# A change to a kernel

A Trainium2 kernel in raw Bass. Each change is traced through the code before it is run; then its result is given, and at the end why.

## The inputs

From the reference program:

~~~python
D_MODEL = 1024
BATCH = 1
SEQ = 1024
DEPTH = 2
DEC_BATCH = 8
DEC_SEQ = 4
PAST_LEN = 1024
PAGE_SIZE = 128
N_META = 16
N_A_LAYERS = (DEPTH + 1) // 2
N_C_LAYERS = DEPTH // 2
W_A = D_MODEL // 2
H_A = 8
DH_A = W_A // H_A
Q_BLOCK = 128
SB_BIAS_INIT = -6.0
W_B = D_MODEL // 2
POOL_WINDOWS = (2, 4, 8, 16)
POOL_GROUPS = len(POOL_WINDOWS)
POOL_GC = W_B // POOL_GROUPS
POOL_MAX = max(POOL_WINDOWS)
INNER_C = 2 * D_MODEL
H_C = 4
DH_C = INNER_C // H_C
CONV_W = 4
CHUNK = 128
EPS = 1e-6
F32 = jnp.float32
kernel_name = 'hybrid_stickbreak_pool_mlstm_decoder_step'
~~~

The reference program's inputs, by name, type and shape:

~~~text
x_prompt: float32 [1, 1024, 1024]
x_sample: float32 [8, 4, 1024]
cache_sb_k: float32 [1, 80, 128, 8, 64]
cache_sb_v: float32 [1, 80, 128, 8, 64]
page_table: int32 [8, 8]
state_pool: float32 [1, 8, 15, 512]
state_C: float32 [1, 8, 4, 512, 512]
state_n: float32 [1, 8, 4, 512]
state_m: float32 [1, 8, 4]
state_conv: float32 [1, 8, 3, 2048]
meta_tokens: float32 [16, 1024]
norm_g: float32 [2, 1024]
final_norm_g: float32 [1024]
w_in_a: float32 [1, 1024, 3072]
w_out_a: float32 [1, 1024, 1024]
sb_bias: float32 [1, 8]
w_pool: float32 [1, 4, 128, 128]
pool_scale: float32 [1, 512]
w_in_c: float32 [1, 1024, 4104]
b_gate_c: float32 [1, 8]
conv_w: float32 [1, 4, 2048]
conv_b: float32 [1, 2048]
w_q: float32 [1, 4, 512, 512]
w_k: float32 [1, 4, 512, 512]
w_v: float32 [1, 4, 512, 512]
skip_c: float32 [1, 2048]
outnorm_g: float32 [1, 2048]
w_out_c: float32 [1, 2048, 1024]
~~~

## The kernel

This version passes the check below. Parts that the changes do not touch are left out, as marked.

~~~python
from contextlib import ExitStack
import concourse.bass as bass
import numpy as np
from concourse import mybir
F32 = mybir.dt.float32
F32R = mybir.dt.float32r
I32 = mybir.dt.int32
BF16 = mybir.dt.bfloat16
ALU = mybir.AluOpType
ACT = mybir.ActivationFunctionType
P = 128
D = 1024
# ... lines 13 to 23 left out
NT = SEQ // P
# ... lines 25 to 34 left out
HC = 4
DH = 512
KH = DH // P
# ... lines 38 to 48 left out
C_ID, C_STRICT, C_CAUSAL, C_META, C_OWN8, C_DEC, C_OWN, C_NSUM, C_RCNT, C_ONE, C_FOLD = 0, 128, 256, 384, 512, 544, 608, 616, 624, 688, 689
# ... lines 50 to 52 left out
def constant_table():
    c = np.zeros((P, C_W), np.float32)
    r = np.arange(P)
    c[:, C_ID:C_ID + P] = np.eye(P)
# ... lines 57 to 86 left out
def chain(eng, sem):
    n = [0]
    def link(ins):
        n[0] += 1
        ins.then_inc(sem, 1)
        eng.wait_ge(sem, n[0])
# ... lines 93 to 101 left out
    def sb(self, name, shape, dt=F32):
        self.place[name] = -(-self.nc.sbuf_base // 32) * 32
        return self.ctx.enter_context(self.nc.sbuf_tensor(f"{self.stage}_{name}", shape, dt))
# ... lines 105 to 111 left out
    def sem(self, name):
        self.sems.append(self.nc.alloc_semaphore(name=f"{self.stage}_{name}"))
        return self.sems[-1]
# ... lines 115 to 137 left out
def norm0_stage(nc, d, const, half, vcol, wcol, bias, biasN, prefT, table, x, work, x_in, w, w_in, xh, xl):
    with ExitStack() as ctx:
# ... lines 140 to 146 left out
        ps = s.ps("ps", [P, 3, BANK])
# ... lines 148 to 181 left out
        def _(pe):
            def turn_constants():
                pe.wait_ge(landed, 16 * n_loads)
                pe.transpose(ps[:, 0, 0:V_ROWS], vrow[:, :], const[0:V_ROWS, C_ID:C_ID + V_ROWS])
                pe.transpose(ps[:, 1, 0:112], wrow[:, :], const[0:112, C_ID:C_ID + 112])
                for g in range(4):
                    last = pe.transpose(ps[:, 2, 120 * g:120 * (g + 1)], prow[:, P * g:P * (g + 1)], const[0:120, C_ID:C_ID + 120])
                last.then_inc(turned, 1)
            pe.wait_ge(const_in, 16)
            for i in range(NT + 1):
# ... lines 192 to 197 left out
                for k in range(KD):
                    last = pe.transpose(tp[:, i % 2, k // 4, P * (k % 4):P * (k % 4) + rows], xn[0:rows, i % 2, P * k:P * (k + 1)],
                                        const[0:rows, C_ID:C_ID + rows])
# ... lines 201 to 230 left out
        def _(dve):
# ... lines 232 to 259 left out
            def save_constants():
                dve.wait_ge(turned, 1)
                dve.tensor_copy(half[:, :], const[:, C_ID:C_CAUSAL])
# ... lines 263 to 278 left out
def even_input(nc, d, const, vcol, prefT, xh, xl, mixT, qT, kT, v, kt, qS, kS, last_rows, pool_bufs, w, w_in, kt_out, v_out):
    u, win, wp, un, edge = pool_bufs
    with ExitStack() as ctx:
# ... lines 282 to 284 left out
        ps = s.ps("ps", [P, 8, BANK])
# ... lines 286 to 337 left out
        def _(pe):
# ... lines 339 to 367 left out
            def turn_rows(g):
                pe.wait_ge(saved, tile_of("u", g) + 1)
                pe.transpose(ps[0:PRE, 6, P * g:P * (g + 1)], u[:, g % 2, PROMPT:PROMPT + PRE], const[:, C_ID:C_ID + P])
                pe.transpose(ps[0:NS, 7, P * g:P * (g + 1)], un[:, g % 2, :], const[:, C_ID:C_ID + P]).then_inc(rows_full, 1)
# ... lines 372 to 376 left out
            def turn_keys(p, g):
# ... lines 378 to 380 left out
                for i in groups_of_keys(g):
                    rows = P if i < NT else R8
                    last = pe.transpose(ps[0:rows, side(r), P * (i % 4):P * (i % 4 + 1)], tok(kT[:, p, :], i), const[:, C_ID:C_ID + P])
# ... lines 384 to 535 left out
def attention_steps(nc, d, const, half, biasB, biasN, biasR, biasR_in, mixT, qT, kT, v, kt_out, v_out, table, kp, k_in, vp0, v_in0):
# ... lines 537 to 542 left out
    with ExitStack() as ctx:
# ... lines 544 to 547 left out
        ps = s.ps("ps", [P, 8, BANK])
# ... lines 549 to 575 left out
        def _(pe):
# ... lines 577 to 598 left out
            def turn(n):
# ... lines 600 to 603 left out
                for m in range(turns[t]):
# ... lines 605 to 607 left out
                    for i, b in enumerate(blocks[4 * m:4 * m + 4]):
                        c0, c1 = (0, META) if b == NT else (META + P * b, META + P * (b + 1))
                        last = pe.transpose(ps[0:c1 - c0, 4 + r % NG, P * i:P * i + rows], pos[0:rows, n % PN, c0:c1], const[0:rows, C_ID:C_ID + rows])
# ... lines 611 to 713 left out
def load_pages(eng, table, cache, b, j0, n, dst, sem):
    for j in range(n):
        page = eng.value_load(table[0:1, PAGES * b + j0 + j:PAGES * b + j0 + j + 1], min_val=0, max_val=cache.shape[0] - 1)
        eng.dma_start(dst[:, j, :], cache[bass.ds(page, 1)].rearrange("o p c -> (o p) c")).then_inc(sem, 16)
def decode_attention(nc, d, const, biasR, biasR_in, mixT, qS, kS, v, table, kp, k_in, vp, v_in, wo_in):
# ... lines 719 to 722 left out
    with ExitStack() as ctx:
# ... lines 724 to 733 left out
        ps = s.ps("ps", [P, 8, BANK])
# ... lines 735 to 759 left out
        def _(pe):
            def turn_page(u, pg):
# ... lines 762 to 766 left out
                for c in range(PAIRS):
                    last = pe.transpose(ps[:, 4 + n % 2, P * c:P * (c + 1)], kp[:, u % KS, pg, P * c:P * (c + 1)], const[:, C_ID:C_ID + P])
# ... lines 769 to 786 left out
            def turn_weights(g):
                pe.wait_ge(a_done, g + 1)
                for m in range(3):
# ... lines 790 to 792 left out
                    if m < 2:
                        for j in range(4):
                            last = pe.transpose(by_sequence(ps[:, 6, P * j:P * (j + 1)]), a[:, P * (4 * m + j):P * (4 * m + j + 1)], const[:, C_ID:C_ID + P])
                    else:
                        last = pe.transpose(by_sequence(ps[0:NS, 6, 0:P]), a[:, PAST:LK], const[:, C_ID:C_ID + P])
# ... lines 798 to 813 left out
            def turn_output(g):
# ... lines 815 to 817 left out
                for c in range(PAIRS):
                    last = pe.transpose(ps[:, 3, P * c:P * (c + 1)], oS[:, P * c:P * (c + 1)], const[:, C_ID:C_ID + P])
# ... lines 820 to 930 left out
_OUTS = {
# ... lines 932 to 936 left out
    "out_n_p": (1, 1, HC, DH), "out_n_s": (1, B, HC, DH),
# ... lines 938 to 940 left out
_RETURNS = ("out_yp", "out_ys", "out_kp", "out_vp", "out_ks", "out_vs", "out_pool_p", "out_pool_s", "out_C_p", "out_C_s",
            "out_n_p", "out_n_s", "out_m_p", "out_m_s", "out_conv_p", "out_conv_s")
# ... lines 943 to 950 left out
def load_gates(nc, sp, d, w, w_in):
    win = d["w_in_c"].rearrange("l (k p) c -> p (l k) c", p=P)
    with nc.allow_non_contiguous_dma(reason="gate weights are a few words per row"):
# ... lines 954 to 962 left out
def norm1_stage(nc, d, const, mixT, mixl, woh, xh, xl, h_dram, w, w_in, wo_a, wo_at, wo_in):
    XS = 4
    with ExitStack() as ctx:
# ... lines 966 to 1020 left out
        def _(pe):
# ... lines 1022 to 1040 left out
            def turn(i):
# ... lines 1042 to 1045 left out
                for k in range(KD):
                    last = pe.transpose(tp[:, i % 2, k // 4, P * (k % 4):P * (k % 4) + rows], xn[0:rows, i % 2, P * k:P * (k + 1)],
                                        const[0:rows, C_ID:C_ID + rows])
# ... lines 1049 to 1155 left out
def odd_input(nc, d, const, wcol, low, rest, mid, xh, xl, cols, metaw, decay8, gate_dram, x_dram, ca_dram, a_dram, b_dram, w, w_in, xr, hw, first):
# ... lines 1157 to 1159 left out
    with ExitStack() as ctx:
# ... lines 1161 to 1175 left out
        ps = s.ps("ps", [P, 8, BANK])
# ... lines 1177 to 1192 left out
        def _(sp):
            with nc.allow_non_contiguous_dma(reason="gate weights, biases and states are a few words per row"):
# ... lines 1195 to 1242 left out
        def _(pe):
# ... lines 1244 to 1260 left out
            def turn_prefixes():
                pe.wait_ge(rows_out, 16)
                for j in range(KI):
                    last = pe.transpose(ps[:, 6, B * CP * j:B * CP * (j + 1)], crow[0:B * CP, P * j:P * (j + 1)], const[0:B * CP, C_ID:C_ID + B * CP])
                last.then_inc(pre_full, 1)
            def turn_rows(m):
# ... lines 1267 to 1272 left out
                last = pe.transpose(ps[0:n, 6, P * (m % 4):P * (m % 4 + 1)], xc[:, m, :], const[:, C_ID:C_ID + P])
                if m % 4 == 3:
                    last.then_inc(row_full, 1)
            def turn_gates():
                pe.wait_ge(exp_s, 1)
                for i in range(NT + 1):
                    rows, c = (P, seq(i)) if i < NT else (SQ, slice(0, SQ))
                    for n, src in enumerate((li, inter, fl, stt)):
                        pe.transpose(ps[0:rows, 7, 16 * i + HC * n:16 * i + HC * (n + 1)], src[:, c], const[0:HC, C_ID:C_ID + HC])
                pe.transpose(ps[0:B, 7, 256:256 + HC], dec[:, NT:NT + B], const[0:HC, C_ID:C_ID + HC]).then_inc(col_full, 1)
# ... lines 1283 to 1465 left out
                    save_rows(mi(t) // 4 - 1)
            save_rows(3)
def square(d, name, e):
    return d[name].rearrange("l h (k p) c -> (l h) p k c", p=P)[e]
def heads(nc, d, const, cols, metaw, decay8, gate_dram, x_dram, ca_dram, num_dram, a_dram, b_dram, mv, den, mid_at, xr, w, first, ahead, ahead_in, ahead_high, tail):
    QM = KH * XT
    order = [NT] + list(range(NT))
    NV, NJ, NU = NT + 1, 2 * KH, 2 * KH * NT
    assert B == NT
    with ExitStack() as ctx:
        s = Space(nc, ctx, "head")
        Cs = s.sb("Cs", [P, 2, KH, DH])
        kwh, kwl = s.sb("kwh", [P, 2, DH], F32R), s.sb("kwl", [P, 2, DH], F32R)
        kb = s.sb("kb", [P, 2, DH], F32R)
        C = s.sb("C", [P, KH, DH])
        num = s.sb("num", [P, 2, DH])
        t1 = s.sb("t1", [P, DH])
        ks, vs = s.sb("ks", [P, DH], F32R), s.sb("vs", [P, DH], F32R)
        kmh, kml = s.sb("kmh", [P, DH], F32R), s.sb("kml", [P, DH], F32R)
        s_num = s.sb("s_num", [NS, DH])
        vh, vl = s.sb("vh", [P, NT + 1, DH], F32R), s.sb("vl", [P, NT + 1, DH], F32R)
        kz = s.sb("kz", [P, KH, XT])
        s.skip_to(mid_at)
        s.sb("xr", [P, KH, XT])
        s.sb("w", [P, 2, KH, DH])
        assert s.place["xr"] == mid_at
        wh = s.sb("wh", [P, 2, KH, DH], F32R)
        q = s.sb("q", [P, KH, XT])
        qm = s.sb("qm", [P, KH, B, NS])
        qn, qs = s.sb("qn", [P, P * (NT - 1)]), s.sb("qs", [P, KH, NS])
        ub = s.sb("ub", [P, XT + NT + B])
# ... lines 1497 to 1502 stand in the diff
        Cs_top = s.sb("Cs_top", [P, KH, DH])
        xl, xh = s.over("xr", "xl", [P, KH, XT], F32R), s.over("kz", "xh", [P, KH, XT], F32R)
        wl = s.over("w", "wl", [P, 2, KH, DH], F32R)
        cr, cl = s.over("Cs", "cr", [P, KH, XT], F32), s.over("Cs", "cl", [P, KH, XT], F32R)
        ch = s.over("Cs", "ch", [P, KH, XT], F32R, 4 * QM)
        ws, scr = s.over("Cs", "ws", [P, XT], F32, 8 * QM), s.over("Cs", "scr", [P, XT], F32, 8 * QM + 4 * XT)
        assert s.place["Cs"] + 8 * QM + 8 * XT <= s.place["ks"] and s.place["t1"] >= s.place["Cs"] + 8 * QM + 4 * XT
        CH_OVER_C = 2
        assert s.place["Cs"] + 4 * QM + 4 * XT * CH_OVER_C <= s.place["C"]
        ps = s.ps("ps", [P, 8, BANK])
        c_in, ub_in, ws_in, n_in, wq_in = (s.sem(n) for n in ("c_in", "ub_in", "ws_in", "n_in", "wq_in"))
        x_in, wv_in, wk_in = first
        cs_in = [s.sem(f"cs_in{j}") for j in range(CSR)]
        cs_out, num_out, c_out, n_out, snum_out, last_out = tail
        xh_done, xl_done, ch_done, cl_done = (s.sem(n) for n in ("xh_done", "xl_done", "ch_done", "cl_done"))
        whv, whk, whq, wlv, wlk, wlq = (s.sem(n) for n in ("whv", "whk", "whq", "wlv", "wlk", "wlq"))
        v_full, vh_done, vl_done, p_full, p_done = (s.sem(n) for n in ("v_full", "vh_done", "vl_done", "p_full", "p_done"))
        ks_full, n0_done, ks_high, ks_done, km_high, km_done, vs_done, qm_zero, qm_done = (
            s.sem(n) for n in ("ks_full", "n0_done", "ks_high", "ks_done", "km_high", "km_done", "vs_done", "qm_zero", "qm_done"))
        n_done, qn_done, arg_done, ex_done = (s.sem(n) for n in ("n_done", "qn_done", "arg_done", "ex_done"))
        s_full, s_done, sh_done, sl_done = (s.sem(n) for n in ("s_full", "s_done", "sh_done", "sl_done"))
        kt_full, kh_done, kl_done, kb_done = (s.sem(n) for n in ("kt_full", "kh_done", "kl_done", "kb_done"))
        kv_full, kv_done, small_full, small_done, num_full, num_done, i_full, i_done, bn_done = (
            s.sem(n) for n in ("kv_full", "kv_done", "small_full", "small_done", "num_full", "num_done", "i_full", "i_done", "bn_done"))
        parts_full, parts_done, fold_full, fold_done, den_done = (
            s.sem(n) for n in ("parts_full", "parts_done", "fold_full", "fold_done", "den_done"))
        vec, var_done, root_done = s.sem("vec"), s.sem("var_done"), s.sem("root_done")
        nsum_full, nsum_done, pad_zero = s.sem("nsum_full"), s.sem("nsum_done"), s.sem("pad_zero")
        whv0, wlv0 = s.sem("whv0"), s.sem("wlv0")
        r1, r2 = cols[:, :, Q_G, :], cols[:, :, Q_STATE, :]
        block = ctx.enter_context(nc.Block())
        def rows_at(i):
            return (P, seq(i)) if i < NT else (SQ, slice(0, SQ))
        def cs(e, b):
            j = cs_slot(e, b)
            return Cs_top[:, :, :] if j == 0 else Cs[:, j - 1]
        def cs_count(e, b):
            j = cs_slot(e, b)
            return 16 * (CS_USES[j] * e + sum(cs_slot(e, a) == j for a in range(b + 1)))
        def s_unit(b, m):
            return 2 * KH * b + m + KH * (b == 0)
        LAST = B - 1
        def halves(h):
            return slice(KH // 2 * h, KH // 2 * (h + 1))
        def c_unit(c, m):
            return 2 * KH * c + m + KH * (c >= 1)
        def unit_bank(u):
            return ps[:, 2 + u % 2, :]
        def hcol(kind, i, e):
            rows = P if i < NT else SQ
            return cols[0:rows, i, kind, e:e + 1]
        @block.sync
        def _(sp):
            def load_x(e):
                sp.wait_ge(v_full, NV * e)
                sp.dma_start(xr[:, :, :], head_tokens(x_dram, e)).then_inc(x_in, 16)
            def load_v(e):
                sp.wait_ge(p_full, NJ * e)
                sp.dma_start(w[:, 0], square(d, "w_v", e)).then_inc(wv_in, 16)
            def load_k(e):
                sp.wait_ge(p_full, NJ * (e - 1) + KH)
                sp.dma_start(w[:, 1], square(d, "w_k", e)).then_inc(wk_in, 16)
            def load_q(e):
                sp.wait_ge(v_full, NV * (e + 1))
                sp.dma_start(w[:, 0], square(d, "w_q", e)).then_inc(wq_in, 16)
# ... lines 1568 to 1574 stand in the diff
                if e >= 1:
                    for j in range(1, CSR):
                        sp.wait_ge(cs_out[j], 16 * CS_USES[j] * e)
                    sp.wait_ge(parts_full, e)
                    sp.wait_ge(kv_full, NU * e)
                sp.dma_start(cr[:, :, :], head_tokens(ca_dram, e)).then_inc(c_in, 16)
            def load_w(e):
                if e >= 1:
                    sp.wait_ge(c_out, 16 * e)
                    sp.wait_ge(den_done, e)
                    for j in range(2):
                        sp.wait_ge(num_out[j], 16 * (NT // 2) * e)
                sp.dma_start(ws[:, :], gate_dram[e:e + 1, XT + NT + B:GW].to_broadcast([P, XT])).then_inc(ws_in, 16)
            def load_ahead():
                num, a, bv, wo, _, _ = ahead
                src = d["w_out_c"].rearrange("l (k p) c -> p (l k) c", p=P)
                sp.wait_ge(v_full, NV * HC)
                sp.wait_ge(p_full, NJ * HC)
                sp.dma_start(a[:, :, :], a_dram.rearrange("k p c -> p k c")[:, :, seq(0)]).then_inc(ahead_in[1], 16)
                sp.dma_start(bv[:, :, :], b_dram.rearrange("k p c -> p k c")[:, :, seq(0)]).then_inc(ahead_in[2], 16)
                sp.dma_start(wo[:, :, :], src[:, 0:WA_K, :]).then_inc(ahead_in[3], 16)
                sp.wait_ge(num_out[0], 16 * (NT // 2) * (HC - 1) + 16)
                sp.dma_start(num[:, :], num_dram[0]).then_inc(ahead_in[0], 16)
# ... lines 1598 to 1609 stand in the diff
                        sp.wait_ge(kv_done, NU * e + s_unit(b, KH - 1) + 1)
                        sp.dma_start(new[b, e], cs(e, b)).then_inc(last_out, 16)
                    sp.wait_ge(num_done, NT * e + b)
                    sp.dma_start(num_dram[b - 1, :, cc], num[:, (b - 1) % 2, :]).then_inc(last_out, 16)
                sp.wait_ge(kv_done, NU * HC)
                sp.dma_start(d["out_C_p"].rearrange("l b h (k p) c -> (l b h) p k c", p=P)[e], C[:, :, :]).then_inc(last_out, 16)
                sp.wait_ge(fold_done, HC)
                sp.dma_start(num_dram[NT, 0:NS, cc], s_num[:, :]).then_inc(last_out, 16)
            for e in range(HC):
                load_c(e)
                load_rows(e)
                load_w(e)
                load_q(e)
                if e + 1 < HC:
                    load_x(e + 1)
                    load_k(e + 1)
                    load_v(e + 1)
            load_ahead()
            store_last()
        @block.gpsimd
        def _(pool):
            old = d["state_C"].rearrange("l b h (k p) c -> (l b) h p k c", p=P)
            new = d["out_C_s"].rearrange("l b h (k p) c -> (l b) h p k c", p=P)
            for part in (vh[:, NT, :], vl[:, NT, :], kmh[:, :], kml[:, :]):
                pool.memset(part.bitcast(F32), 0.0).then_inc(pad_zero, 1)
            pool.memset(qm[:, :, :, :], 0.0).then_inc(qm_zero, 1)
            for e in range(HC):
                cc = slice(DH * e, DH * (e + 1))
                def load(b):
                    pool.dma_start(cs(e, b), old[b, e]).then_inc(cs_in[cs_slot(e, b)], 16)
                def store_num(c):
                    pool.wait_ge(num_done, NT * e + c + 1)
                    pool.dma_start(num_dram[c, :, cc], num[:, c % 2, :]).then_inc(num_out[c % 2], 16)
                if e >= 1:
                    pool.wait_ge(cs_out[0], 16 * CS_USES[0] * e)
                load(0)
                pool.wait_ge(p_full, NJ * (e + 1))
                for b in range(1, CSR):
                    load(b)
                for b in range(B if e < HC - 1 else LAST):
                    pool.wait_ge(kv_done, NU * e + s_unit(b, KH - 1) + 1)
                    pool.dma_start(new[b, e], cs(e, b)).then_inc(cs_out[cs_slot(e, b)], 16)
                    if b >= 1:
                        store_num(b - 1)
                        if b + CSR - 1 < B:
                            a, n = ((b, 6) if b == 4 else (b - 2, 7)) if e < HC - 1 and b in (4, 5) else (b - 1, b + CSR - 1)
                            pool.wait_ge(cs_out[cs_slot(e, a)], cs_count(e, a))
                            load(n)
                if e == HC - 1:
                    break
# ... lines 1660 to 1669 stand in the diff
        @block.tensor
        def _(pe):
            def three(out, ah, al, bh, bl, start, stop):
                pe.matmul(out, ah, bh, start=start, stop=False)
                pe.matmul(out, ah, bl, start=False, stop=False)
                return pe.matmul(out, al, bh, start=False, stop=stop)
            def value_tile(e, n):
                i = order[n]
                rows, c = rows_at(i)
                if n == 0 and e >= 1:
                    pe.wait_ge(wlv, 2 * e)
                    pe.wait_ge(parts_done, e)
                elif n == 1 and e >= 1:
                    pe.wait_ge(den_done, e)
                if n >= 2:
                    pe.wait_ge(vl_done, NV * e + n - 1)
                pe.wait_ge(xl_done, NV * e + n + 1)
                for k in range(KH):
                    if n == 0 and e == 0:
                        pe.wait_ge(wlv0, k + 1)
                    last = three(ps[0:rows, 7 - n % 2, :], xh[:, k, c], xl[:, k, c], wh[:, 0, k, :], wl[:, 0, k, :], k == 0, k == KH - 1)
                last.then_inc(v_full, 1)
            def fold(e):
                pe.wait_ge(parts_done, e + 1)
                pe.wait_ge(num_done, NT * (e + 1))
                pe.matmul(ps[0:NS, 4, :], const[:, C_FOLD:C_FOLD + NS], t1[:, :], start=True, stop=True).then_inc(fold_full, 1)
            def project(e, j):
                m, slot = j % KH, (1 if j < KH else 0)
                if j == 0:
                    pe.wait_ge(wlk, 2 * (e + 1))
                    pe.wait_ge(cl_done, KH * (e + 1))
# ... lines 1701 to 1714 left out
            def turn_special(e):
# ... lines 1716 to 1718 left out
                for k in range(KH):
                    pe.transpose(ps[:, 6, B * k:B * (k + 1)], nrow[:, P * k:P * (k + 1)], const[0:B, C_ID:C_ID + B])
                for k in range(KH):
                    last = pe.transpose(ps[0:SQ, 7, P * k:P * (k + 1)], kz[:, k, 0:SQ], const[:, C_ID:C_ID + P])
                last.then_inc(ks_full, 1)
            def turn_keys(e, c):
# ... lines 1725 to 1728 left out
                for k in range(KH):
                    last = pe.transpose(ps[:, 1, P * k:P * (k + 1)], kz[:, k, seq(c)], const[:, C_ID:C_ID + P])
# ... lines 1731 to 1747 left out
                    pe.wait_ge(nsum_done, e + 1)
                pe.wait_ge(cs_in[cs_slot(e, b)], cs_count(e, b))
                for k in range(KH):
                    last = pe.matmul(ps[NS * k:NS * (k + 1), 7, :], qm[:, k, b, :], cs(e, b)[:, k, :], start=(b == 0), stop=(b == B - 1))
                if b == B - 1:
                    last.then_inc(parts_full, 1)
            def sample_state(e, b, m):
                u = s_unit(b, m)
                if m == 0:
                    pe.wait_ge(kb_done, B * e + b + 1)
                    if b == 0:
                        pe.wait_ge(vs_done, e + 1)
                pe.wait_ge(kv_done, NU * e + u - 1)
                pe.matmul(unit_bank(u), kb[:, b % 2, P * m:P * (m + 1)], vs[:, :], start=True, stop=True).then_inc(kv_full, 1)
            def prompt_state(e, c):
                pe.wait_ge(kl_done, NT * e + c + 1)
                for m in range(KH):
                    u, col = c_unit(c, m), slice(P * m, P * (m + 1))
                    if u >= 2:
                        pe.wait_ge(kv_done, NU * e + u - 1)
                    last = three(unit_bank(u), kwh[:, c % 2, col], kwl[:, c % 2, col], vh[:, c, :], vl[:, c, :], True, c >= 1)
                    if c == 0:
                        last = three(unit_bank(u), kmh[:, col], kml[:, col], vh[:, NT, :], vl[:, NT, :], False, True)
                    last.then_inc(kv_full, 1)
                    if c == 0:
                        query_sums(e, m)
            def key_sums(e):
                pe.wait_ge(ks_done, e + 1)
                pe.wait_ge(km_done, e + 1)
                pe.matmul(ps[0:B, 7, :], const[:, C_NSUM:C_NSUM + B], ks[:, :].bitcast(F32), start=True, stop=True).then_inc(nsum_full, 1)
            def query_sums(e, m):
                one = const[:, C_ONE:C_ONE + 1]
                if m == 0:
                    pe.wait_ge(qn_done, e + 1)
                for c in range(2 * m + 1, min(2 * m + 3, NT)):
                    pe.matmul(ps[:, 6, 80 + c:81 + c], qn[:, P * (c - 1):P * c], one, start=True, stop=True)
                if m == KH - 1:
                    for k in range(KH):
# ... lines 1786 to 1791 stand in the diff
            def intra(e, c):
                x = (c + 2) % 3
                one = const[:, C_ONE:C_ONE + 1]
                den_c = ps[:, 6, 64 + c:65 + c]
                pe.wait_ge(sl_done, (NT + 2) * e + c + 3)
                if c == 0:
                    three(ps[:, 5, :], sTh[0:SQ, 1, :], sTl[0:SQ, 1, :], vh[0:SQ, NT, :], vl[0:SQ, NT, :], True, False)
                    pe.matmul(den_c, sT[0:SQ, 1, :], one[0:SQ], start=True, stop=False)
                three(ps[:, 5, :], sTh[:, x, :], sTl[:, x, :], vh[:, c, :], vl[:, c, :], c >= 1, True)
                pe.matmul(den_c, sT[:, x, :], one, start=(c >= 1), stop=True).then_inc(num_full, 1)
            def inter(e, c):
                pe.wait_ge(num_done, NT * e + c)
                if c >= 2:
                    pe.wait_ge(i_done, (NT - 1) * e + c - 1)
                for k in range(KH):
                    pe.wait_ge(kv_done, NU * e + c_unit(c - 1, k) + 1)
                    last = pe.matmul(ps[:, 4, :], q[:, k, seq(c)], C[:, k, :], start=(k == 0), stop=(k == KH - 1))
                    if k == KH - 1:
                        last.then_inc(i_full, 1)
                    sample_state(e, c, k)
            for e in range(HC):
                for n in range(NV):
                    value_tile(e, n)
                    if n == 1 and e >= 1:
                        fold(e - 1)
                for j in range(NJ):
                    project(e, j)
                    if j == KH + 1:
                        turn_special(e)
                turn_keys(e, 0)
# ... lines 1822 to 1971 left out
        def _(dve):
# ... lines 1973 to 1983 left out
                dve.tensor_tensor(vl[0:rows, i, :], ps[0:rows, 7 - n % 2, :], vh[0:rows, i, :].bitcast(F32), ALU.subtract).then_inc(vl_done, 1)
            def low_c(e, k):
                dve.wait_ge(ch_done, KH * e + k + 1)
                dve.tensor_tensor(cl[:, k, :], cr[:, k, :], ch[:, k, :].bitcast(F32), ALU.subtract).then_inc(cl_done, 1)
            def low_w(slot, high, done, e):
                dve.wait_ge(high, e + 1)
                dve.tensor_tensor(wl[:, slot], w[:, slot], wh[:, slot].bitcast(F32), ALU.subtract).then_inc(done, 1)
            def low_half(slot, high, done, e, h):
                dve.wait_ge(high, 2 * e + h + 1)
                dve.tensor_tensor(wl[:, slot, halves(h)], w[:, slot, halves(h)], wh[:, slot, halves(h)].bitcast(F32), ALU.subtract).then_inc(done, 1)
            def sample_values(e):
                dve.wait_ge(vl_done, NV * e + 1)
                for r, src in enumerate((vh, vl, vh, vl)):
                    last = dve.tensor_copy(vs[NS * r:NS * (r + 1), :], src[0:NS, NT, :].bitcast(F32))
                last.then_inc(vs_done, 1)
            def log_weights(e, c):
                if c == 0:
                    dve.wait_ge(ub_in, 16 * (e + 1))
                    if e >= 1:
                        dve.wait_ge(s_done, NT * e)
                    dve.scalar_tensor_tensor(ex[0:NS, 0, 0:NS], ub[0:NS, 0:NS], hcol(Q_G, NT, e)[0:NS], const[0:NS, C_OWN8:C_OWN8 + NS], ALU.add, ALU.min)
                    dve.scalar_tensor_tensor(ex[0:SQ, 1, :], ub[0:SQ, seq(0)], hcol(Q_G, NT, e), const[0:SQ, C_META:C_META + P], ALU.add, ALU.min)
                x = (c + 2) % 3
                dve.scalar_tensor_tensor(ex[:, x, :], ub[:, seq(c)], hcol(Q_G, c, e), const[:, C_CAUSAL:C_CAUSAL + P], ALU.add, ALU.min).then_inc(arg_done, 1)
            def decayed_keys(e, k):
                if k == 0:
                    dve.wait_ge(ws_in, 16 * (e + 1))
                    dve.wait_ge(p_done, NJ * e + KH)
                c = slice(NS, XT)
                link(dve.tensor_tensor(scr[:, c], kz[:, k, c], ws[:, c], ALU.mult))
                dve.tensor_reduce(sn[:, k, 0:1], scr[:, NS:SQ + P], mybir.AxisListType.X, ALU.add)
# ... lines 2015 to 2022 stand in the diff
                    if c == NT - 1:
                        last.then_inc(n_done, 1)
                        dve.wait_ge(n_done, e + 1)
                    else:
                        link(last)
            def query_normalisers(e, m):
                dve.wait_ge(p_done, NJ * e + KH + m + 1)
                z = nall[:, m, 0:1]
                by_chunk = bass.AP(z.tensor, z.offset, [z.ap[0], [1, NT - 1], [0, P]])
                dst = qn if m == 0 else scr[:, 0:P * (NT - 1)]
                link(dve.tensor_tensor(dst.rearrange("p (c t) -> p c t", t=P), q[:, m, SQ + P:XT].rearrange("p (c t) -> p c t", t=P), by_chunk, ALU.mult))
                if m >= 1:
                    last = dve.tensor_tensor(qn[:, :], qn[:, :], scr[:, 0:P * (NT - 1)], ALU.add)
                    if m < KH - 1:
                        link(last)
            def sample_queries(e):
                if e == 0:
                    dve.wait_ge(qm_zero, 1)
                z = n0[:, 0, 0:1]
                by_token = bass.AP(z.tensor, z.offset, [z.ap[0], [B, KH], [1, B], [0, TS]])
                dve.tensor_tensor(qs.rearrange("p k (b t) -> p k b t", t=TS), q[:, :, 0:NS].rearrange("p k (b t) -> p k b t", t=TS), by_token, ALU.mult).then_inc(qn_done, 1)
                for k in range(KH):
                    a = qm[:, k, 0, 0:1]
                    last = dve.tensor_copy(bass.AP(a.tensor, a.offset, [a.ap[0], [NS + TS, B], [1, TS]]), q[:, k, 0:NS].rearrange("p (b t) -> p b t", t=TS))
                last.then_inc(qm_done, 1)
            def special(e):
                dve.wait_ge(ks_full, e + 1)
                dve.tensor_copy(n0[:, :, :], ps[:, 6, 0:KH * B].rearrange("p (k b) -> p k b", b=B)).then_inc(n0_done, 1)
                dve.wait_ge(ks_high, e + 1)
                dve.wait_ge(km_high, e + 1)
# ... lines 2053 to 2063 left out
                    dve.tensor_tensor(sT[0:SQ, 1, :], ps[0:SQ, 0, P:2 * P], ex[0:SQ, 1, :], ALU.mult)
                    dve.tensor_tensor(sT[:, 2, :], ps[:, 0, 2 * P:3 * P], ex[:, 2, :], ALU.mult).then_inc(s_done, 1)
                else:
                    dve.tensor_tensor(sT[:, x, :], ps[:, 0, 0:P], ex[:, x, :], ALU.mult).then_inc(s_done, 1)
            def low_scores(e, c):
                x, n = (c + 2) % 3, (NT + 2) * e
                if c == 0:
                    dve.wait_ge(sh_done, n + 1)
                    dve.tensor_tensor(sTl[0:NS, 0, 0:NS], sT[0:NS, 0, 0:NS], sTh[0:NS, 0, 0:NS].bitcast(F32), ALU.subtract).then_inc(sl_done, 1)
                    dve.wait_ge(sh_done, n + 2)
                    dve.tensor_tensor(sTl[0:SQ, 1, :], sT[0:SQ, 1, :], sTh[0:SQ, 1, :].bitcast(F32), ALU.subtract).then_inc(sl_done, 1)
                dve.wait_ge(sh_done, n + c + 3)
                dve.tensor_tensor(sTl[:, x, :], sT[:, x, :], sTh[:, x, :].bitcast(F32), ALU.subtract).then_inc(sl_done, 1)
            def low_keys(e, c):
                dve.wait_ge(kh_done, NT * e + c + 1)
                dve.scalar_tensor_tensor(kwl[:, c % 2, :], ps[:, 1, :], hcol(Q_STATE, c, e), kwh[:, c % 2, :].bitcast(F32), ALU.mult, ALU.subtract).then_inc(kl_done, 1)
            def sample_states(e, b, ms=range(KH)):
                for m in ms:
                    u = s_unit(b, m)
                    dve.wait_ge(kv_full, NU * e + u + 1)
                    if m == 0:
                        dve.wait_ge(cs_in[cs_slot(e, b)], cs_count(e, b))
                    dve.scalar_tensor_tensor(cs(e, b)[:, m, :], cs(e, b)[:, m, :], ub[:, XT + NT + b:XT + NT + b + 1], unit_bank(u),
                                             ALU.mult, ALU.add).then_inc(kv_done, 1)
            def prompt_states(e, c, ms=range(KH)):
                for m in ms:
                    u = c_unit(c, m)
                    dve.wait_ge(kv_full, NU * e + u + 1)
                    if c == 0:
                        dve.tensor_copy(C[:, m, :], unit_bank(u)).then_inc(kv_done, 1)
                    else:
                        dve.scalar_tensor_tensor(C[:, m, :], C[:, m, :], ub[:, XT + c:XT + c + 1], unit_bank(u), ALU.mult, ALU.add).then_inc(kv_done, 1)
            def sample_norms(e):
                dve.wait_ge(nsum_full, e + 1)
                dve.scalar_tensor_tensor(nrow[:, :], nrow[:, :], decay8[:, e:e + 1], ps[0:B, 7, :], ALU.mult, ALU.add).then_inc(nsum_done, 1)
            def sample_small(e):
# ... lines 2100 to 2105 stand in the diff
                dst = num[:, c % 2, :]
                if c == 0:
                    dve.tensor_copy(dst, ps[:, 5, :]).then_inc(num_done, 1)
                else:
                    dve.wait_ge(i_done, (NT - 1) * e + c)
                    dve.tensor_tensor(dst, dst, ps[:, 5, :], ALU.add).then_inc(num_done, 1)
            def moments(e, c):
                dve.wait_ge(num_done, NT * e + c + 1)
                dve.bn_stats(bn[:, c, :], num[:, c % 2, :]).then_inc(bn_done, 1)
            def denominators(e):
                link(dve.tensor_tensor(dq[:, 1:NT], ps[:, 6, 81:80 + NT], cols[:, 1:NT, Q_INTER, e], ALU.mult))
                dve.tensor_tensor(den[:, 1:NT, e], dq[:, 1:NT], ps[:, 6, 65:64 + NT], ALU.add)
                dve.tensor_copy(den[:, 0, e:e + 1], ps[:, 6, 64:65])
                link(dve.tensor_scalar(ds[:, 0:1], ps[0:NS, 6, 88:89], hcol(Q_INTER, NT, e)[0:NS], None, ALU.mult))
                dve.tensor_tensor(den[0:NS, NT, e:e + 1], ds[:, 0:1], ps[0:NS, 6, 72:73], ALU.add).then_inc(den_done, 1)
            def folded(e):
                dve.wait_ge(fold_full, e + 1)
                dve.scalar_tensor_tensor(s_num[:, :], ps[0:NS, 4, :], hcol(Q_INTER, NT, e)[0:NS], s_num[:, :], ALU.mult, ALU.add).then_inc(fold_done, 1)
                dve.wait_ge(fold_done, e + 1)
                link(dve.bn_stats(bn[0:NS, NT, :], s_num[:, :]))
                for i in range(NT + 1):
                    rows = P if i < NT else NS
                    last = dve.bn_aggr(mv[0:rows, i, e, :], bn[0:rows, i, :])
                link(last)
            def low_outputs_ahead():
                for k in range(HA_K):
                    dve.wait_ge(ahead_high, k + 1)
                    dve.tensor_tensor(ahead[4][:, k, :], ahead[3][:, k, :], ahead[5][:, k, :].bitcast(F32), ALU.subtract)
            def scales():
                link(dve.scalar_tensor_tensor(den[:, :, :], den[:, :, :], -1.0, den[:, :, :], ALU.mult, ALU.max))
                link(dve.tensor_tensor(den[:, :, :], den[:, :, :], cols[:, :, Q_FLOOR, :], ALU.max))
# ... lines 2137 to 2215 left out
def odd_output(nc, d, const, cols, h_dram, num_dram, a_dram, b_dram, mid_at, ahead, ahead_in, tail):
    with ExitStack() as ctx:
# ... lines 2218 to 2226 left out
        a = (ahead[1], s.sb("a1", [P, KI, P]))
        bv = (ahead[2], s.sb("b1", [P, KI, P]))
        h = s.sb("h", [P, 2, D])
        g, sq = s.sb("g", [P, D]), s.sb("sq", [P, D])
        r1, r2 = cols[:, :, Q_G, :], cols[:, :, Q_STATE, :]
        stat = s.sb("stat", [P, 2, 2])
        a_s, b_s = s.sb("a_s", [P, KI, NS]), s.sb("b_s", [P, KI, NS])
        assert s.place["b_s"] == s.place["a_s"] + 4 * KI * NS
        parts = s.over("a_s", "parts", [P, 2, BANK], F32)
        wo_a, wol_a, woh_a = ahead[3:]
        wol_b = s.over("wo_b", "wol_b", [P, KI - WA_K, D], F32R)
        ol = [s.over(f"a{j}", f"ol{j}", [P, KI, P], F32R) for j in range(2)]
        oh = [s.over(f"b{j}", f"oh{j}", [P, KI, P], F32R) for j in range(2)]
        ps = s.ps("ps", [P, 8, BANK])
        wo_in = [s.sem(f"wo_in{j}") for j in range((KI - WA_K) // 2)]
        num_in, a_in, b_in = ([ahead_in[j], s.sem(n)] for j, n in enumerate(("num_in1", "a_in1", "b_in1")))
        h_in, y_out = ([s.sem(f"{n}{j}") for j in range(2)] for n in ("h_in", "y_out"))
        g_in = s.sem("g_in")
        woh_done, wol_done, hn_done, t_full, t_done, o_done, oh_done, ol_done = (
            s.sem(n) for n in ("woh_done", "wol_done", "hn_done", "t_full", "t_done", "o_done", "oh_done", "ol_done"))
        y_full, h_done, ss_done, msq_done, rms_done, inv_done, y_done = (
            s.sem(n) for n in ("y_full", "h_done", "ss_done", "msq_done", "rms_done", "inv_done", "y_done"))
        as_in, bs_in, hs_done, raw_used, parts_done, fold_full = (
            s.sem(n) for n in ("as_in", "bs_in", "hs_done", "raw_used", "parts_done", "fold_full"))
        turned = [0, NT] + list(range(1, NT))
        block = ctx.enter_context(nc.Block())
        src_w = d["w_out_c"].rearrange("l (k p) c -> p (l k) c", p=P)
        cs_out, num_out, c_out, n_out, snum_out, last_out = tail
        def heads_stored(eng):
            for j in range(2):
                eng.wait_ge(num_out[j], 16 * (NT // 2 * HC - 1))
# ... lines 2258 to 2266 stand in the diff
            return turned.index(i)
        def slot(i):
            return 1 if i == NT else i % 2
        def nums_in(i):
            return 16 * (1 if i == NT else i // 2 + 1 + i % 2)
        def woh_at(k):
            return woh_a[:, k, :] if k < HA_K else woh_b[:, k - HA_K, :]
        def wo_at(k):
            return wo_a[:, k, :] if k < WA_K else wo_b[:, k - WA_K, :]
        def wol_at(k):
            return wol_a[:, k, :] if k < WA_K else wol_b[:, k - WA_K, :]
        @block.sync
        def _(sp):
            def load(i):
                j, (_, c) = i % 2, rows_at(i)
                sp.wait_ge(t_full, HC * (2 if i == 1 else place(i - 2) + 1))
                sp.dma_start(num[j][:, :], num_dram[i]).then_inc(num_in[j], 16)
                if i >= 2:
                    sp.wait_ge(y_full, 2 * (i - 1))
                sp.dma_start(a[j][:, :, :], a_dram.rearrange("k p c -> p k c")[:, :, c]).then_inc(a_in[j], 16)
                sp.dma_start(bv[j][:, :, :], b_dram.rearrange("k p c -> p k c")[:, :, c]).then_inc(b_in[j], 16)
            def load_sample_gates():
                _, c = rows_at(NT)
                sp.dma_start(a_s[:, :, :], a_dram.rearrange("k p c -> p k c")[:, :, c]).then_inc(as_in, 16)
                sp.dma_start(b_s[:, :, :], b_dram.rearrange("k p c -> p k c")[:, :, c]).then_inc(bs_in, 16)
            def load_rows(i):
                m, (rows, _) = place(i), rows_at(i)
                j = m % 2
                if m >= 2:
                    sp.wait_ge(y_out[j], 16 * (m // 2))
                src = h_dram[i] if i < NT else h_dram[i, S0:R8]
# ... lines 2298 to 2324 left out
        def _(pe):
            def turn(i):
                rows, _ = rows_at(i)
                m = place(i)
                for e in range(HC):
# ... lines 2330 to 2332 left out
                    for k in range(KH):
                        last = pe.transpose(ps[:, e, P * k:P * k + rows], num[slot(i)][0:rows, DH * e + P * k:DH * e + P * (k + 1)], const[0:rows, C_ID:C_ID + rows])
# ... lines 2335 to 2555 left out
def program(nc, d, h_dram, gate_dram, x_dram, ca_dram, a_dram, b_dram, num_dram):
    with ExitStack() as ctx:
        s = Space(nc, ctx, "all")
        const = s.sb("const", [P, C_W])
# ... lines 2560 to 2575 left out
        tail = ([s.sem(f"cs_out{j}") for j in range(CSR)], [s.sem("num_out0"), s.sem("num_out1")], s.sem("c_out"), s.sem("n_out"), s.sem("snum_out"), s.sem("last_out"))
# ... lines 2577 to 2656 left out
~~~

## The check

Each version is built for the chip and then run in the instruction-level simulator with its race detector on. The run must end, and the outputs must be finite and agree with the reference within bounds. A version can fail by a data race, a semaphore race, a deadlock, NaN or inf, wrong values, a read of memory that it has not written, or a refusal by the build. The simulator fills memory that was never written with NaN and refuses most reads of bytes that still belong to an earlier tile.

## Change 1, to the kernel above

~~~diff
--- before.py
+++ after.py
@@ -1497,6 +1497,7 @@
         ex, sT = s.sb("ex", [P, 3, P]), s.sb("sT", [P, 3, P])
         sTh, sTl = s.sb("sTh", [P, 3, P], F32R), s.sb("sTl", [P, 3, P], F32R)
         nrow = s.sb("nrow", [B, DH])
+        n_rows = s.sb("n_rows", [KH, P])
         n0, sn, nall = s.sb("n0", [P, KH, B]), s.sb("sn", [P, KH, NT]), s.sb("nall", [P, KH, NT])
         dq, ds = s.sb("dq", [P, NT]), s.sb("ds", [NS, 2])
         bn = s.sb("bn", [P, NT + 1, 6])
@@ -1568,7 +1569,7 @@
             def load_rows(e):
                 if e >= 1:
                     sp.wait_ge(kv_done, NU * e)
-                    sp.wait_ge(n_out, 16 * e + 16 * KH * e)
+                    sp.wait_ge(n_out, 32 * e)
                 sp.dma_start(ub[:, :], gate_dram[e:e + 1, 0:XT + NT + B].to_broadcast([P, XT + NT + B])).then_inc(ub_in, 16)
                 sp.dma_start(nrow[:, :], d["state_n"].rearrange("l b h c -> (l b) (h c)")[:, DH * e:DH * (e + 1)]).then_inc(n_in, 16)
             def load_c(e):
@@ -1598,12 +1599,8 @@
             def store_last():
                 e, cc = HC - 1, slice(DH * (HC - 1), DH * HC)
                 new = d["out_C_s"].rearrange("l b h (k p) c -> (l b) h p k c", p=P)
-                sp.wait_ge(n_done, HC)
-                with nc.allow_non_contiguous_dma(reason="512 words"):
-                    for m in range(KH):
-                        sp.dma_start(d["out_n_p"].rearrange("l b h (k p o) -> (l b h) p k o", p=P, o=1)[e, :, m],
-                                     nall[:, m, NT - 1:NT]).then_inc(last_out, 16)
                 sp.wait_ge(small_done, HC)
+                sp.dma_start(d["out_n_p"].rearrange("l b h (k p) -> (l b h) k p", p=P)[e], n_rows[:, :]).then_inc(last_out, 16)
                 sp.dma_start(d["out_n_s"].rearrange("l b h c -> (l b) (h c)")[:, cc], nrow[:, :]).then_inc(last_out, 16)
                 for b in range(LAST, B + 1):
                     if b < B:
@@ -1660,10 +1657,7 @@
                 store_num(NT - 1)
                 pool.wait_ge(kv_done, NU * (e + 1))
                 pool.dma_start(d["out_C_p"].rearrange("l b h (k p) c -> (l b h) p k c", p=P)[e], C[:, :, :]).then_inc(c_out, 16)
-                with nc.allow_non_contiguous_dma(reason="512 words"):
-                    for m in range(KH):
-                        pool.dma_start(d["out_n_p"].rearrange("l b h (k p o) -> (l b h) p k o", p=P, o=1)[e, :, m],
-                                       nall[:, m, NT - 1:NT]).then_inc(n_out, 16)
+                pool.dma_start(d["out_n_p"].rearrange("l b h (k p) -> (l b h) k p", p=P)[e], n_rows[:, :]).then_inc(n_out, 16)
                 pool.dma_start(d["out_n_s"].rearrange("l b h c -> (l b) (h c)")[:, cc], nrow[:, :]).then_inc(n_out, 16)
                 pool.wait_ge(fold_done, e + 1)
                 pool.dma_start(num_dram[NT, 0:NS, cc], s_num[:, :]).then_inc(snum_out, 16)
@@ -1786,6 +1780,8 @@
                         pe.matmul(ps[0:NS, 6, 88:89], qs[:, k, :], one, start=(k == 0), stop=(k == KH - 1))
             def small(e):
                 one = const[:, C_ONE:C_ONE + 1]
+                pe.wait_ge(n_done, e + 1)
+                pe.transpose(ps[0:KH, 6, P:2 * P], nall[:, :, NT - 1], const[:, C_ID:C_ID + P])
                 pe.wait_ge(sl_done, (NT + 2) * e + 1)
                 pe.matmul(ps[0:NS, 6, 72:73], sT[0:NS, 0, 0:NS], one[0:NS], start=True, stop=True)
                 three(ps[0:NS, 4, :], sTh[0:NS, 0, 0:NS], sTl[0:NS, 0, 0:NS], vh[0:NS, NT, :], vl[0:NS, NT, :], True, True).then_inc(small_full, 1)
@@ -2015,8 +2011,6 @@
                 last = dve.tensor_reduce(sn[:, k, 1:NT], scr[:, SQ + P:XT].rearrange("p (c t) -> p c t", t=P), mybir.AxisListType.X, ALU.add)
                 link(last)
             def normalisers(e):
-                if e >= 1:
-                    dve.wait_ge(n_out, 16 * (KH + 1) * e)
                 link(dve.tensor_copy(nall[:, :, 0], sn[:, :, 0]))
                 for c in range(1, NT):
                     last = dve.scalar_tensor_tensor(nall[:, :, c], nall[:, :, c - 1], ub[:, XT + c:XT + c + 1], sn[:, :, c], ALU.mult, ALU.add)
@@ -2100,6 +2094,8 @@
                 dve.wait_ge(small_full, e + 1)
                 if e >= 1:
                     dve.wait_ge(snum_out, 16 * e)
+                    dve.wait_ge(n_out, 32 * e)
+                dve.tensor_copy(n_rows[:, :], ps[0:KH, 6, P:2 * P])
                 dve.tensor_copy(s_num[:, :], ps[0:NS, 4, :]).then_inc(small_done, 1)
             def numerator(e, c):
                 dve.wait_ge(num_full, NT * e + c + 1)
@@ -2258,9 +2254,9 @@
             for j in range(CSR):
                 eng.wait_ge(cs_out[j], 16 * (CS_USES[j] * HC - (j == cs_slot(HC - 1, B - 1))))
             eng.wait_ge(c_out, 16 * (HC - 1))
-            eng.wait_ge(n_out, 16 * (KH + 1) * (HC - 1))
+            eng.wait_ge(n_out, 32 * (HC - 1))
             eng.wait_ge(snum_out, 16 * (HC - 1))
-            eng.wait_ge(last_out, 16 * (KH + 6))
+            eng.wait_ge(last_out, 16 * 7)
         def rows_at(i):
             return (P, seq(i)) if i < NT else (NS, slice(0, NS))
         def place(i):
~~~

### Trace

1. The hunks in order.
- H1: new SBUF tensor `n_rows`, [KH, P] = [4, 128] fp32, 512 bytes a partition.
- H2: the `n_out` wait in `load_rows` goes from 80e to 32e.
- H3: `store_last` loses the `n_done` wait and four column DMAs from `nall`. It gains one DMA from `n_rows` behind `small_done`, on `last_out`.
- H4: the pool's four DMAs from `nall` become one DMA from `n_rows`, on `n_out`.
- H5: `small` gains a `n_done` wait and a transpose of `nall[:, :, NT - 1]` into `ps[0:4, 6, 128:256]`.
- H6: `normalisers` loses its `n_out` wait.
- H7: `sample_small` gains a `n_out` wait of 32e and a copy from bank 6 into `n_rows`.
- H8: `heads_stored` waits for `n_out` 96 and `last_out` 112.

2. Counts. The pool loop breaks at `e == HC - 1` before the H4 lines, so `n_out` is raised for e = 0, 1, 2 by two DMAs each: 32, 64, 96. `load_rows` and `sample_small` wait for 32, 64, 96 at e = 1, 2, 3, and `heads_stored` waits for 96. Each value is a whole head's total. Head e's stores come after `kv_done` reaches 64(e+1), which follows the waits for 32e, so two heads never mix in one count.
For `last_out`, the old list is 4 (n_p) + 1 (n_s) + 1 (`new[7, e]`) + 2 (`num_dram[6]`, `num_dram[7]`) + 1 (C_p) + 1 (`s_num`) = 10 = KH + 6. The new list is 1 + 6 = 7, which matches `16 * 7`.

3. Shapes and values. `nall[:, :, 7]` is [128, 4] with a step of 8 elements, fp32, and the identity is [128, 128] fp32. The output is [4, 128] on partitions 0..3, inside bank 6. Row k, column p holds `nall[p, k, 7]`. The DRAM view `"l b h (k p) -> (l b h) k p"` at [e] is [4, 128], with element 128k + p. The old DMA wrote `nall[p, m, 7]` to 128m + p, so the layouts agree. The copy reads one PSUM input and writes SBUF from partition 0. H1 adds 512 bytes, and the total cannot be formed from the printed lines.

4. Does the transpose read finished normalisers? `pe.wait_ge(n_done, e + 1)` is met by `last.then_inc(n_done, 1)` on the c = 7 step, with values 1, 2, 3, 4. Can it deadlock? `normalisers` needs `sn` from `decayed_keys`, which waits on `ws_in` and `p_done`. `query_normalisers` reads `nall` and feeds `qn_done`, which `query_sums(e, 0)` awaits on TensorE. The TensorE and VectorE call orders are left out. The printed waits form no cycle.

5. Does the H7 copy see the transpose complete? It follows `dve.wait_ge(small_full, e + 1)`, raised by the last matmul of `small`. The Trainium skill's TensorE page ("TensorE: Matmul & The Clock Gate") states that matmuls start and end in program order and that a transpose is a matmul. The earlier transpose is therefore complete when `small_full` rises.

6. H6 removes the wait that guarded `nall` against the DMA readers. Those readers are gone, and the new reader is the TensorE transpose. `normalisers(e+1)` rewrites `nall` on VectorE after `sample_small(e)`, which waited for `small_full` = e+1. That wait closes the write-after-read. The same wait also covered the `nrow` store. VectorE's only printed write of `nrow` is `sample_norms`. It acts on the row that `load_rows` loads behind `n_out` ≥ 32e, so that cover remains.

7. `n_rows`: who writes, who reads? VectorE writes it in `sample_small(e)`. For e = 3 the sync engine reads after `sp.wait_ge(small_done, HC)`, an increment on the VectorE instruction right behind the copy. For e = 0..2 the pool reads after `pool.wait_ge(kv_done, NU * (e + 1))`, with values 64, 128, 192, and after `store_num(7)` waits on `num_done` 8(e+1). These are VectorE increments from the last chunk of the head. The place of `sample_small` in the VectorE order is left out. The rewrite for e ≥ 1 waits for `n_out` 32e, the full count of the previous head's store.

8. Written-bits of bank 6. The Trainium skill's PSUM page ("PSUM — Partial Sum Buffer") says a first matmul clears the bits of the whole bank on its quadrant, here partitions 0..31. Is any accumulation group open at that point? `88:89` opens and closes inside `query_sums(e, 3)`. `den_c` for c = 0 opens and closes inside `intra`. `small` is a separate call, so nothing is open across it. The next line, `ps[0:NS, 6, 72:73]` with `start=True`, clears bits only, so columns 128..255 keep their data for the copy. Other printed users take columns 0..31, 64..72 and 81..88, all disjoint from 128..255.

9. Bank conflict on the write side. The transpose writes bank 6, quadrant 0, gated only by `n_done`, ahead of the `sl_done` wait. VectorE reads bank 6 in `special(e)` (`n0` from columns 0..31) and in `denominators(e-1)`. The latter is closed by `pe.wait_ge(den_done, e)` in `value_tile`. For `special`, `sample_queries` reads `n0` and raises `qn_done`, which `query_sums(e, 0)` awaits. Whether `small` follows that point is in the left-out order, so no fault is shown here.

10. Bank conflict on the read side. Before the change, VectorE read bank 6 only before the chunk work (`special`) and after it (`denominators`). The new copy reads bank 6, quadrant 0, in the middle of the head. What does TensorE write there after `small`? `intra(e, c)` writes `den_c = ps[:, 6, 64 + c:65 + c]` on all four quadrants. For e = 0, c = 0 its only printed wait is `sl_done` ≥ 3. `small(0)` waits for `sl_done` ≥ 1, and `low_scores(0, 0)` raises 1, 2, 3 in one call.
- Suppose `sample_small(0)` comes after `low_scores(0, 0)` on VectorE, as its dependence on `sl_done` ≥ 1 through `small_full` forces. Then `sl_done` = 3 says nothing about the copy.
- TensorE can finish `small`, pass the wait for 3, and write column 64 of bank 6 while VectorE copies columns 128..255.
- `intra` has no wait on `small_done`. No printed TensorE line waits on it, and the diff adds none.
- The same PSUM page says two engines in one bank and quadrant collide even on disjoint columns, and it tells authors to guard by bank, not by address.
- For later c, `intra(e, c)` waits on `sl_done` 10e + c + 3. `query_sums` also writes columns 81..88.
- If `intra(e, 0)` were issued before `small`, the first later write would be `intra(e, 1)`, and the order would then rest on lines left out.

11. Weighing. Counts, shapes, values and the `nall` and `n_rows` orderings close. The open fault is step 10: a VectorE read of bank 6 with no printed semaphore against TensorE's next write into the same bank and quadrant. It arises at head 0, chunk 0, before any output is compared. Step 9 is a lesser possibility of the same kind. Intervening waits in the left-out TensorE order could order the pair. The forecast is a PSUM bank conflict reported as a data race.

Verdict before the run: it fails with a data race (chance of passing: 40 in 100).

### Result

The version failed with a data race.

~~~text
PsumBankConflict: PSUM bank conflict (core 0): DVE READ(head_ps) and the earlier PE WRITE(head_ps) both use PSUM bank 6, partitions 0-31, and nothing orders them: the earlier instruction is PE instruction #6816 and engine DVE is only synchronized with PE instructions through #6802.
Prior Instruction I-13478 :  PE Matmult out=[dt.float32@head_ps_set+3136:[[4096, 128], [1, 1]]] in=[dt.float32@all_const_set+688:[[721, 128], [1, 1]], dt.float32@head_sT_set+256:[[384, 128], [1, 128]]] start_tensor_calc=False stop_tensor_calc=True tile_size=(128, 128) tile_position=(0, 0)  update:S[head_num_full]++1
Current Instruction I-17545 : DVE TensorCopy wait:S[head_small_full]>=1 out=[dt.float32@head_n_rows_set:[[128, 4], [1, 128]]] in=[dt.float32@head_ps_set+3200:[[4096, 4], [1, 128]]] 
~~~

## Trying a fix

Step 10 found it: DVE's `n_rows` copy (I-17545) is synchronized only through PE #6802, while #6816 is `intra(e, 0)` writing bank 6, column 64. TensorE must await `small_done` there; step 9's early transpose should also follow the `sl_done` wait.

~~~diff
--- before.py
+++ after.py
@@ -1782,6 +1782,6 @@
                 one = const[:, C_ONE:C_ONE + 1]
                 pe.wait_ge(n_done, e + 1)
+                pe.wait_ge(sl_done, (NT + 2) * e + 1)
                 pe.transpose(ps[0:KH, 6, P:2 * P], nall[:, :, NT - 1], const[:, C_ID:C_ID + P])
-                pe.wait_ge(sl_done, (NT + 2) * e + 1)
                 pe.matmul(ps[0:NS, 6, 72:73], sT[0:NS, 0, 0:NS], one[0:NS], start=True, stop=True)
                 three(ps[0:NS, 4, :], sTh[0:NS, 0, 0:NS], sTl[0:NS, 0, 0:NS], vh[0:NS, NT, :], vl[0:NS, NT, :], True, True).then_inc(small_full, 1)
@@ -1793,4 +1793,5 @@
                 if c == 0:
                     three(ps[:, 5, :], sTh[0:SQ, 1, :], sTl[0:SQ, 1, :], vh[0:SQ, NT, :], vl[0:SQ, NT, :], True, False)
+                    pe.wait_ge(small_done, e + 1)
                     pe.matmul(den_c, sT[0:SQ, 1, :], one[0:SQ], start=True, stop=False)
                 three(ps[:, 5, :], sTh[:, x, :], sTl[:, x, :], vh[:, c, :], vl[:, c, :], c >= 1, True)
~~~

`small_done` rises once per head, behind both copies, so e + 1 orders the bank 6 read before the first `den_c` write. The new risk is a deadlock if `sample_small` needs a later TensorE instruction; synchronization through #6802, ahead of the eight matmuls ending at #6816, speaks against it. Bank 4's reuse also makes `sample_small` likely to precede `numerator(e, 0)`. The moved transpose inherits the ordering of the old column 72 write. A hidden second fault remains possible, but a pass is likely. Chance of passing: 86 in 100.

The patched version passed the check.

The run confirms that the version passes and that holding `intra(e, 0)` before `den_c` does not deadlock; the patched version was not run on a chip. The wait cures the fault. It orders a little more than the fault needs: `small_done` also covers the `s_num` copy, where an increment on the `n_rows` copy alone would do. The moved transpose was not tested alone, so its need is unproven. That `sample_small` precedes `numerator(e, 0)` was a guess at left-out order.

## Why change 1 failed

The rule, in the Trainium skill's page "PSUM — Partial Sum Buffer": two engines in one bank and quadrant need an order, even on disjoint columns. Before the change `intra` wrote the same column, but `sample_small` read only bank 4, so its timing against `den_c` did not matter.

On a chip (not run), an overlap in time raises a collision error and can give the copy wrong data, by the same page.

The trace in hindsight. Step 10 decided it.

Step 8 is false in "Other printed users take columns 0..31, 64..72 and 81..88": `value_tile` writes all 512 columns of bank 6 through `7 - n % 2` for n = 1, 3, 5, 7. Steps 9 and 10 name only `special` and `denominators` as VectorE's readers of bank 6; both omit the `vl` subtraction, which reads it for those n.

The failing run settles that `small` precedes `intra(0, 0)` and that no left-out wait orders the pair. Steps 4, 6, 7 and 9 rested on left-out call orders. Step 9's suspicion, the transpose against `special`, was not reported. The patched version puts that transpose behind the `sl_done` wait, and its pass does not tell whether the move was needed.

To carry over. When a change adds a VectorE read of spare columns in a PSUM bank, list the TensorE writes to that bank and quadrant issued after the semaphore that the read waits on. Each must be ordered against the read, and one wait on TensorE before the first of them is enough; disjoint columns give no protection.
